# A change to a kernel

A Trainium2 kernel in Tile. Each change is traced through the code before it is run; then its result is given, and at the end why.

## The inputs

From the reference program:

~~~python
D_MODEL = 1024
BATCH = 1
SEQ = 1024
DEPTH = 1
DEC_BATCH = 8
DEC_SEQ = 16
PAST_LEN = 512
CHUNK = 64
BAND_CHUNKS = 8
WINDOW = BAND_CHUNKS * CHUNK
ATT_HEADS = 16
ATT_HEAD_DIM = 64
ATT_WIDTH = ATT_HEADS * ATT_HEAD_DIM
MAX_REL = 256
SSD_WIDTH = 2 * D_MODEL
SSD_HEAD_DIM = 64
SSD_HEADS = SSD_WIDTH // SSD_HEAD_DIM
SSD_GROUPS = 4
SSD_STATE = 128
CONV_WIDTH = 4
CONV_CH = SSD_WIDTH + 2 * SSD_GROUPS * SSD_STATE
N_BRANCH = 2
EPS = 1e-6
IN_SIZES = (ATT_WIDTH, ATT_WIDTH, ATT_WIDTH, ATT_WIDTH, SSD_WIDTH, CONV_CH, SSD_HEADS, N_BRANCH * D_MODEL)
IN_DIM = sum(IN_SIZES)
IN_SPLITS = tuple(int(v) for v in np.cumsum(IN_SIZES)[:-1])
kernel_name = "hybrid_chunkband_ssd_streaming_step"
_drawn_inputs = setup_inputs
def setup_inputs(seed: int = 0) -> dict:
    key = jax.random.key(seed)
    ks = jax.random.split(key, 32)
    f32 = jnp.float32
    rows = min(WINDOW, PAST_LEN)
    nrm = lambda k, shp, sc: jax.random.normal(k, shp, f32) * sc
    dt0 = jnp.exp(jax.random.uniform(ks[20], (DEPTH, SSD_HEADS), f32, np.log(1e-3), np.log(1e-1)))
    return {
        "x_prompt": nrm(ks[0], (BATCH, SEQ, D_MODEL), 1.0),
        "x_sample": nrm(ks[1], (DEC_BATCH, DEC_SEQ, D_MODEL), 1.0),
        "c_prompt": nrm(ks[2], (BATCH, D_MODEL), 1.0),
        "c_sample": nrm(ks[3], (DEC_BATCH, D_MODEL), 1.0),
        "cache_k": nrm(ks[4], (DEPTH, DEC_BATCH, rows, ATT_HEADS, ATT_HEAD_DIM), 1.0),
        "cache_v": nrm(ks[5], (DEPTH, DEC_BATCH, rows, ATT_HEADS, ATT_HEAD_DIM), 1.0),
        "state_conv": nrm(ks[6], (DEPTH, DEC_BATCH, CONV_WIDTH - 1, CONV_CH), 1.0),
        "state_ssm": nrm(ks[7], (DEPTH, DEC_BATCH, SSD_HEADS, SSD_HEAD_DIM, SSD_STATE), 0.5),
        "norm_g": 1.0 + nrm(ks[8], (DEPTH, D_MODEL), 0.02),
        "w_ada": nrm(ks[9], (DEPTH, D_MODEL, 3 * D_MODEL), 0.5 * D_MODEL ** -0.5),
        "b_ada": nrm(ks[10], (DEPTH, 3 * D_MODEL), 0.01),
        "w_in": nrm(ks[11], (DEPTH, D_MODEL, IN_DIM), D_MODEL ** -0.5),
        "q_norm_g": 1.0 + nrm(ks[12], (DEPTH, ATT_HEAD_DIM), 0.02),
        "k_norm_g": 1.0 + nrm(ks[13], (DEPTH, ATT_HEAD_DIM), 0.02),
        "rel_bias": nrm(ks[14], (DEPTH, ATT_HEADS, 2 * MAX_REL + 1), 0.1),
        "w_att_proj": nrm(ks[15], (DEPTH, ATT_WIDTH, D_MODEL), ATT_WIDTH ** -0.5),
        "conv_w": nrm(ks[16], (DEPTH, CONV_WIDTH, CONV_CH), CONV_WIDTH ** -0.5),
        "conv_b": nrm(ks[17], (DEPTH, CONV_CH), 0.01),
        "dt_bias": dt0 + jnp.log(-jnp.expm1(-dt0)),
        "a_log": jnp.log(jax.random.uniform(ks[18], (DEPTH, SSD_HEADS), f32, 1.0, 16.0)),
        "d_skip": 1.0 + nrm(ks[19], (DEPTH, SSD_HEADS), 0.1),
        "ssd_norm_g": 1.0 + nrm(ks[21], (DEPTH, SSD_WIDTH), 0.02),
        "w_ssd_proj": nrm(ks[22], (DEPTH, SSD_WIDTH, D_MODEL), SSD_WIDTH ** -0.5),
        "w_out": nrm(ks[23], (DEPTH, D_MODEL, D_MODEL), D_MODEL ** -0.5),
    }
def setup_inputs(seed=0):
    import zlib
    import numpy as np
    out = dict(_drawn_inputs(seed))
    spreads = {}
    factors = {'cache_k': 8.0,
     'cache_v': 7.56,
     'q_norm_g': 8.0,
     'k_norm_g': 2.81,
     'rel_bias': 8.0,
     'conv_b': 3.789,
     'd_skip': 4.985,
     'ssd_norm_g': 8.0}
    for name, (base, spread) in spreads.items():
        noise = np.random.default_rng([zlib.crc32(name.encode()), seed]).standard_normal(out[name].shape)
        drawn = base * np.exp(spread * noise) if base else spread * noise
        out[name] = __import__('jax').numpy.asarray(drawn.astype(out[name].dtype))
    for name, factor in factors.items():
        out[name] = (out[name] * factor).astype(out[name].dtype)
    return out
~~~

## The kernel

This version passes the check below. Parts that the changes do not touch are left out, as marked.

~~~python
from contextlib import ExitStack
import concourse.bass as bass
import concourse.tile as tile
from concourse import mybir
from concourse._compat import with_exitstack
F32 = mybir.dt.float32
F32R = mybir.dt.float32r
AF = mybir.ActivationFunctionType
ALU = mybir.AluOpType
P = 128
D = 1024
KT = D // P
NP = 1024
NB = 8
NS = 16
NT = NP + NB * NS
G3 = NT // 3
NH = 16
HD = 64
NU = NH // 2
NPAIR = 16
NG = 4
PPG = NPAIR // NG
NCV = 24
HALO = 3
RW = HALO + NP + NB * (HALO + NS)
EPS = 1e-6
AHEAD = 2
GATED = (0, 1, 2, 4, 5, 6, 8, 9, 10, 13)
BIG = -1e30
COLS = 53184
QCOLS = 1024
VCOLS = 6 * 1024
RCOLS = 16 * NT + 4 * 1024 + 1280 + 32
FCOLS = COLS - RCOLS - QCOLS - VCOLS
NQ = 3 * P
C_ID, C_U, C_UB, C_ONE, C_BLK, C_BM, C_SEL, C_S4, C_BM4 = 0, 128, 256, 384, 512, 640, 648, 680, 712
NCONST = 716
PARAMS = [("norm_g", KT), ("b_ada", 24), ("conv_w", NCV * 4), ("conv_b", NCV), ("qk_g", 2), ("dskip", NPAIR),
          ("ssd_g", NPAIR), ("dt_bias", 32), ("a_log", 32)]
NPAR = sum(w for _, w in PARAMS)
class NoSlot(Exception):
    pass
class Arena:
    def __init__(self, base, cols):
        self.base = base
        self.cols = cols
        self.live = {}
        self.freed = []
        self.clock = 0
    def set_layout(self, start, spec):
        slots = {}
        at = start
        for tag, n, size in spec:
            slots[tag] = []
            for _ in range(n):
                slots[tag].append((at, size))
                at += size
        assert at <= self.cols, at
        return slots
    def alloc(self, slots, tag, cols):
        best = None
        for at, size in slots[tag]:
            assert cols <= size, (tag, cols, size)
            if any(a < at + size and at < a + s for a, s in self.live.items()):
                continue
            age = 0
            for a, s, t in self.freed:
                if a < at + size and at < a + s:
                    age = max(age, t)
            if best is None or age < best[0]:
                best = (age, at, size)
        if best is None:
            raise NoSlot(f"{tag}: {sorted(self.live.items())}")
        _, at, size = best
        self.live[at] = size
        return at
    def release(self, at):
        size = self.live.pop(at)
        self.clock += 1
        self.freed = [(a, s, t) for a, s, t in self.freed if not (at <= a and a + s <= at + size)]
        self.freed.append((at, size, self.clock))
class Buf:
    def __init__(self, arena, at, cols):
        self.arena, self.at, self.cols = arena, at, cols
        v = arena.base[:, at:at + cols]
        if v.dtype == F32R:
            self.r, self.ap = v, v.bitcast(F32)
        else:
            self.ap = v
    def free(self):
        self.arena.release(self.at)
@with_exitstack
def trunk_kernel(ctx: ExitStack, tc: tile.TileContext, h):
    nc = tc.nc
    sb = ctx.enter_context(tc.tile_pool(name="sb", bufs=1))
    psd = ctx.enter_context(tc.tile_pool(name="psd", bufs=2, space=bass.MemoryType.PSUM))
    psg = ctx.enter_context(tc.tile_pool(name="psg", bufs=4, space=bass.MemoryType.PSUM))
    pss = ctx.enter_context(tc.tile_pool(name="pss", bufs=1, space=bass.MemoryType.PSUM))
    drp = ctx.enter_context(tc.tile_pool(name="drp", bufs=1, space=bass.MemoryType.DRAM))
    base = sb.tile([P, FCOLS], F32, name="arena")
    arena = Arena(base, FCOLS)
    rbase = sb.tile([P, RCOLS], F32R, name="rarena")
    rarena = Arena(rbase, RCOLS)
    class Part:
        def __init__(self, name, cols, side):
            self.name, self.cols, self.side = name, cols, side
            self.arena, self.pool = Arena(None, cols), None
        def phase(self, name, dtype):
            assert not self.arena.live
            self.close()
            with tc.using_default_side(self.side):
                self.pool = tc.tile_pool(name=f"{self.name}_{name}", bufs=1)
                self.arena.base = self.pool.__enter__().tile([P, self.cols], dtype, name=f"{self.name}a_{name}")
        def close(self):
            if self.pool is not None:
                self.pool.__exit__(None, None, None)
    qpart, vpart = Part("q", QCOLS, "left"), Part("v", VCOLS, "right")
    qarena, varena = qpart.arena, vpart.arena
    q_phase, v_phase = qpart.phase, vpart.phase
    ctx.callback(qpart.close)
    ctx.callback(vpart.close)
    uid = [0]
    def nm(s):
        uid[0] += 1
        return f"{s}{uid[0]}"
    def pg(cols=512):
        return psg.tile([P, 512], F32, tag="g", name=nm("g"))[:, :cols]
    fixed = [0]
    def fix(cols):
        a = fixed[0]
        fixed[0] += cols
        return base[:, a:a + cols]
    cst = fix(NCONST)
    cpar = fix(NPAR)
    par, at = {}, 0
    for n, w in PARAMS:
        par[n] = cpar[:, at:at + w]
        at += w
    sel_r = rbase[:, RCOLS - 32:]
    silc = fix(KT * 32)
    modt = fix(24 * 9)
    amod = fix(KT * 9)
    cwh, cbh = par["conv_w"], par["conv_b"]
    nega = fix(32)
    eps1 = fix(1)
    fixed[0] = (fixed[0] + 31) // 32 * 32
    ident = cst[:, C_ID:C_ID + P]
    upper = cst[:, C_U:C_U + P]
    upperb = cst[:, C_UB:C_UB + P]
    ones = cst[:, C_ONE:C_ONE + P]
    blk = cst[:, C_BLK:C_BLK + P]
    bmask = cst[:, C_BM:C_BM + NB]
    sel = cst[:, C_SEL:C_SEL + 32]
    sel4 = cst[:, C_S4:C_S4 + 9]
    s4i = cst[:, C_S4:C_S4 + 32]
    bmask4 = cst[:, C_BM4:C_BM4 + 4]
    H0 = 0
    W0 = H0 + 16 * NT
    Z0 = fixed[0] + 2 * 1024
    XW = 3 * 288 + 2 * 256
    L_RAW = arena.set_layout(fixed[0], [("raw", 2, 1024)])
    L_ATT = arena.set_layout(Z0, [("Q", 1, 18 * P), ("T", 5, NT), ("S", 8, 640), ("U", 2, 640), ("K", 4, 512), ("q", 2, 256), ("d", 2, 256),
                                  ("p", 2, 128), ("n", 2, 36 + 3 * 16), ("t", 4, 14)])
    L_ATT["Z"] = L_ATT["T"][2:]
    L_SSD = arena.set_layout(Z0, [("X", 1, XW), ("R", 2, 1184), ("t", 8, 36), ("pad", 1, 576), ("T", 9, NT), ("Y", 1, 1184), ("H", 1, 1024),
                                  ("g", 3, G3)])
    L_HEAD = dict(L_SSD, T=[x for x in L_SSD["T"] if x[0] + x[1] <= Z0 + 7 * NT], Y=[])
    L_START = arena.set_layout(Z0, [("T", 11, NT), ("ada", 5, 1024), ("e", 2, 256), ("t", 2, 40)])
    L_TAIL = arena.set_layout(Z0, [("T", 15, NT)])
    L_SM = arena.set_layout(Z0 + 15 * NT, [("e", 2, 384)])
    L_H = rarena.set_layout(H0, [("h", 16, NT)])
    L_W = rarena.set_layout(W0, [("w", 4, 1024)])
    L_WA = rarena.set_layout(W0, [("w", 2, 1024)])
    L_QR = rarena.set_layout(W0 + 2 * 1024, [("q", 3, 1024)])
    L_Q = qarena.set_layout(0, [("q", 1, 1024)])
    L_ST = rarena.set_layout(W0 + 4 * 1024, [("b", 4, P), ("s", 2, P), ("x", 2, 2 * P)])
    L_W3 = varena.set_layout(0, [("w", 2, 3 * 1024)])
    L_QS = qarena.set_layout(0, [("ada", 1, 1024)])
    L_VA = varena.set_layout(0, [("ada", 6, 1024)])
    L_VT = varena.set_layout(0, [("T", 5, 1184)])
    v_open = [False]
    def alloc(lay, tag, cols):
        if lay is L_Q:
            try:
                return alloc(L_QR, tag, cols)
            except NoSlot:
                pass
        if lay is L_SSD and tag == "H":
            try:
                return Buf(qarena, qarena.alloc(L_QS, "ada", cols), cols)
            except NoSlot:
                pass
        if lay is L_Q or lay is L_QS:
            return Buf(qarena, qarena.alloc(lay, tag, cols), cols)
        if lay is L_W3 or lay is L_VT or lay is L_VA:
            return Buf(varena, varena.alloc(lay, tag, cols), cols)
        if lay is L_H or lay is L_W or lay is L_WA or lay is L_QR or lay is L_ST:
            return Buf(rarena, rarena.alloc(lay, tag, cols), cols)
        if (lay is L_SSD or lay is L_HEAD or lay is L_TAIL) and tag == "T" or lay is L_HEAD and tag == "Y":
            if v_open[0]:
                try:
                    return alloc(L_VT, "T", cols)
                except NoSlot:
                    pass
        return Buf(arena, arena.alloc(lay, tag, cols), cols)
    q_phase("start", F32)
    v_phase("start", F32)
    blocked = [""]
    def walloc(lay, tag, cols):
        while True:
            try:
                return alloc(lay, tag, cols)
            except NoSlot as x:
                blocked[0] = str(x)
                yield None
    x0_ = Z0
    xv = []
    for w in (288, 288, 288, 256, 256):
# ... lines 220 to 224 left out
    late = tc.keep_in_program_order
    att_d = drp.tile([NU, P, NT], F32, name="att_d")
    y_d = drp.tile([NPAIR, P, NT], F32, name="y_d")
    acs_d = drp.tile([32, NT], F32, name="acs_d")
    eacs_d = drp.tile([32, NT], F32, name="eacs_d")
    dt_d = drp.tile([64, NT], F32, name="dt_d")
    gate_d = drp.tile([16, P, NT], F32, name="gate_d")
    def rsqrt_small(v):
        nc.gpsimd.memset(v[2], -0.5)
        nc.gpsimd.tensor_tensor(v[1], v[0], v[2], ALU.pow)
        for _ in range(2):
            nc.gpsimd.tensor_tensor(v[2], v[1], v[1], ALU.mult)
            nc.gpsimd.tensor_tensor(v[2], v[2], v[0], ALU.mult)
            nc.gpsimd.tensor_scalar(v[2], v[2], -0.5, 1.5, ALU.mult, ALU.add)
            nc.gpsimd.tensor_tensor(v[1], v[1], v[2], ALU.mult)
# ... lines 240 to 243 left out
    def job(*raw):
        jobs.append([len(parts) + i for i in range(len(raw))])
        parts.extend(raw)
    def w_ahead():
        while not hold[0] and loaded[0] < len(parts) and len(wraw) < 2:
            b = alloc(L_RAW, "raw", 1024)
            dma(b.ap, parts[loaded[0]])
            wraw[loaded[0]] = b
            loaded[0] += 1
    def w_split(i, keep=lambda x: x):
        n = len(jobs[i])
        if i not in wsplit:
            lay = L_W3 if n == 3 else L_WA if 1 < i < jobs_att[0] else L_W
            hi = alloc(lay, "w", n * 1024)
# ... lines 258 to 264 left out
        w_ahead()
        b = wraw.pop(jobs[i][j])
        c = slice(j * 1024, (j + 1) * 1024)
        keep(nc.scalar.activation(hi.r[:, c], b.ap, AF.Copy))
# ... lines 269 to 272 left out
    def w_left(i):
        return i < len(jobs) and (i not in wsplit or wsplit[i][2] < len(jobs[i]))
    def get_w(i):
        while w_left(i):
            w_split(i)
        return wsplit[i][:2]
    def w_wait(i):
        while w_left(i):
            try:
                w_split(i)
            except NoSlot as x:
                blocked[0] = str(x)
                yield None
        return wsplit[i][:2]
    def w_next(i):
        if w_left(i + 1):
            try:
                w_split(i + 1)
            except NoSlot:
                pass
    def w_done(i):
        hi, lo, _ = wsplit.pop(i)
        hi.free()
        lo.free()
# ... lines 297 to 308 left out
    def dense(ops, evict, nk=KT, outs=1, last=False, wide=False, order=(0, 1, 2), other=False):
# ... lines 310 to 312 left out
        def mm(ps, o, g, k, parts=(0, 1)):
            tok = slice(g * G3, (g + 1) * G3)
            wc = slice((k * outs + o) * P, (k * outs + o + 1) * P)
            kh, kl = ops[k]
            if 0 in parts:
                nc.tensor.matmul(ps, hi.r[:, wc], kh.r[:, tok], start=k == 0, stop=False)
                nc.tensor.matmul(ps, hi.r[:, wc], kl.r[:, tok], start=False, stop=False)
            if 1 in parts:
                nc.tensor.matmul(ps, lo.r[:, wc], kh.r[:, tok], start=False, stop=k == nk - 1)
        for o in range(outs):
            if wide or (last and o == outs - 1):
                if wide or other:
                    acc = [pg(G3) for _ in range(3)]
                else:
                    sp = pss.tile([P, 2, 512], F32, tag="s", name=nm("s"))
                    acc = [psd.tile([P, G3], F32, tag="d", name=nm("d")) for _ in range(2)] + [sp[:, 0, :G3]]
# ... lines 329 to 343 left out
            for g in order:
                if g == 2 and att_left[0] == 0:
                    ps = pss.tile([P, 2, 512], F32, tag="s", name=nm("s"))[:, 0, :G3]
                else:
                    ps = psd.tile([P, G3], F32, tag="d", name=nm("d"))
# ... lines 349 to 358 left out
    def dense_tok(evict):
# ... lines 360 to 362 left out
        for t in range(9):
            ps = psd.tile([P, NQ], F32, tag="d", name=nm("d"))
# ... lines 365 to 387 left out
    def ada_load(k):
        ws = [alloc(L_VA if 2 < k < 6 else L_QS if (k, i) == (2, 1) else L_START, "ada", 1024) for i in range(2)]
        for i, w in enumerate(ws):
            dma(w.ap, h["wada1"][k][:, i * 1024:(i + 1) * 1024])
        wada.append(ws)
# ... lines 393 to 428 left out
    def mod_cols(ps, w, width, late=late):
        for k in range(KT):
            j = k % 4
            c, o = divmod(k, KT // len(w))
            o *= width
            late(nc.tensor.matmul(ps[32 * j:32 * j + 32, :], s3[:, k, :], w[c].ap[:, o:o + width], start=k < 4, stop=k >= 4,
                                  tile_position=(0, 32 * j)))
    def mod_sum(p2, me, js, late=late):
        for i, j in enumerate(js):
            late(nc.tensor.matmul(p2[:, 9 * i:9 * i + 9], me[:, i * P:(i + 1) * P], sel4, start=True, stop=True))
    def mod_bias(p2, js, late=late):
        for i, j in enumerate(js):
            late(nc.vector.tensor_scalar(m3[:, j, :], p2[:, 9 * i:9 * i + 9], par["b_ada"][:, j:j + 1], None, ALU.add))
    ms = {}
    def mod_a(k):
        w = wada[k]
        ps = pg(256)
        me = ms[k] = alloc(L_START, "e", 256)
        mod_cols(ps, w, 256)
        for x in w:
            x.free()
        late(nc.scalar.activation(me.ap, ps, AF.Copy))
        if k + 6 < KT:
            ada_load(k + 6)
    p2s = {}
    def mod_b(k):
        p2 = p2s[k] = pg(18)
        me = ms.pop(k)
        mod_sum(p2, me.ap, (k, 8 + k))
        me.free()
    def mod_c(k):
        p2 = p2s.pop(k)
        mod_bias(p2, (k,))
        late(nc.vector.tensor_scalar(a3[:, k, :], p2[:, 9:18], par["b_ada"][:, 8 + k:9 + k], par["norm_g"][:, k:k + 1], ALU.add, ALU.mult))
    def samples(x):
        return x.ap[:, NP:].rearrange("p (b q) -> p b q", q=NS)
    def norm_x(k, eng):
        x = xs_in[k]
        late(eng.tensor_tensor(x.ap, x.ap, rbc.ap, ALU.mult))
    ht = {}
    def h_samples(k):
        x, t = xs_in[k], alloc(L_START, "T", NT)
        ht[k] = t
        ts_ = samples(t)
        late(nc.vector.tensor_tensor(ts_, samples(x), a3[:, k, 1:].unsqueeze(2).to_broadcast([P, NB, NS]), ALU.mult))
        late(nc.vector.tensor_tensor(ts_, ts_, m3[:, k, 1:].unsqueeze(2).to_broadcast([P, NB, NS]), ALU.add))
    def h_high(k, cuts=(slice(0, NP),), full=True):
        x, t = xs_in[k], ht[k]
        for c in cuts:
            late(nc.scalar.activation(hhi[k].r[:, c], x.ap[:, c], AF.Identity, scale=a3[:, k, 0:1], bias=m3[:, k, 0:1]))
        if full:
            late(nc.scalar.activation(t.ap[:, :NP], x.ap[:, :NP], AF.Identity, scale=a3[:, k, 0:1], bias=m3[:, k, 0:1]))
        else:
            late(nc.vector.tensor_scalar(t.ap[:, :NP], x.ap[:, :NP], a3[:, k, 0:1], m3[:, k, 0:1], ALU.mult, ALU.add))
        late(nc.scalar.activation(hhi[k].r[:, NP:], t.ap[:, NP:], AF.Copy))
        x.free()
    def h_low(k):
        late(nc.vector.tensor_tensor(hlo[k].r, ht[k].ap, hhi[k].ap, ALU.subtract))
        ht.pop(k).free()
    first = []
    w01 = []
    def start_mm(k, wpart, hop, units=(0, 1)):
        for i in units:
            if i and wpart:
                continue
            n = 64 if i else P
            for g in range(3):
                late(nc.tensor.matmul(first[3 * i + g], w01[i][wpart].r[:, k * n:k * n + n], hop[k].r[:, groups[g]],
                                      start=k == 0 and wpart == 0 and hop is hhi, stop=k == KT - 1 and hop is hlo))
# ... lines 498 to 506 left out
    for _ in range(2):
# ... lines 508 to 510 left out
    for _ in range(2):
# ... lines 512 to 529 left out
        ps = pg(G3)
# ... lines 531 to 540 left out
    for ps, tok in zip(rp, groups):
# ... lines 542 to 544 left out
    sp = pss.tile([P, 2, 512], F32, tag="s", name=nm("s"))
    for i in range(6):
        first.append(sp[:, i, :G3] if i < 2 else psd.tile([P, G3], F32, tag="d", name=nm("d")) if i < 4 else pg(G3))
# ... lines 548 to 575 left out
    def ev_z(z):
        def ev(o, g, tok, ps):
            nc.scalar.activation(z.ap[:, tok], ps, AF.Tanh, scale=0.5)
            nc.vector.scalar_tensor_tensor(z.ap[:, tok], z.ap[:, tok], 1.0, ps, ALU.add, ALU.mult)
        return ev
# ... lines 581 to 587 left out
    clock = [0.0]
    credit = [0.0]
    urgent, paced = [], []
    def ready(cond):
        while not cond():
            yield -1.0
    def until(t):
        while clock[0] < t:
            yield -1.0
    def pause(t):
        yield from until(clock[0] + t)
    def stored(*bufs):
        def wait():
            yield from pause(9000)
            for b in bufs:
                b.free()
        urgent.append(wait())
    def step(lst):
        for g in list(lst):
            try:
                c = next(g)
            except StopIteration:
                lst.remove(g)
                return True
            if c is not None and c >= 0:
                clock[0] += c
                credit[0] -= c
                return True
        return False
    def run(items):
        idle = 0
        for dgen, up, pp, ratio in items:
            urgent.extend(up)
            paced.extend(pp)
            while True:
# ... lines 623 to 634 left out
                else:
                    clock[0] += 100.0
                    idle += 1
                    assert idle < 1000, "stuck " + blocked[0]
        while urgent or paced:
            if step(urgent) or step(paced):
                idle = 0
            else:
                clock[0] += 100.0
                idle += 1
                assert idle < 1000, "stuck " + blocked[0]
    def token_sums(w32, rows, s, dst):
        ps = pg(G3)
        for g in range(3):
            nc.tensor.matmul(ps[32 * g:32 * g + 32, :], w32, s.ap[:, g * G3:(g + 1) * G3], start=True, stop=True,
                             tile_position=(0, 32 * g))
        nc.scalar.activation(s.ap[:96, :G3], ps[:96, :], AF.Copy)
        yield 1280
        for g in range(3):
            dma(dst[:, g * G3:(g + 1) * G3], s.ap[32 * g:32 * g + rows, :G3])
        s.free()
    def rsqrt_dram(d0, d1, nrow, width, b):
        n = nrow * 9
        v = [b.ap[:, i * n:(i + 1) * n] for i in range(3)]
        yield from pause(2300)
        dma(v[0], d0.rearrange("a b -> (a b)").rearrange("(p j) -> p j", p=P))
        nc.gpsimd.tensor_scalar(v[0], v[0], 1.0 / width, EPS, ALU.mult, ALU.add)
        rsqrt_small(v)
        yield from pause(6500 + 220 * n)
        dma(d1.rearrange("a b -> (a b)").rearrange("(p j) -> p j", p=P), v[1])
        b.free()
        yield from pause(2300)
    sfree = [0.0]
    zs = {0: z_first}
    def attention(u):
        st = {"n": 0}
        lay = L_ATT
        big = "Z" if u == NU - 1 else "T"
        def dense_gen():
# ... lines 674 to 677 left out
            def ev(t, ps):
                c = qk.ap[:, 2 * t * P:2 * (t + 1) * P]
                nc.scalar.activation(c, ps[:, :2 * P], AF.Copy)
                s = alloc(lay, "q", 2 * P)
                nc.scalar.activation(s.ap, ps[:, :2 * P], AF.Square)
                nc.vector.tensor_copy(v.ap[:, t * P:(t + 1) * P], ps[:, 2 * P:])
                nc.vector.tensor_reduce(nb.ap[:, 4 * t:4 * t + 4], s.ap.rearrange("p (h d) -> p h d", d=HD), mybir.AxisListType.X, ALU.add)
                s.free()
                st["n"] = t + 1
            yield from dense_tok(ev)
            dma(h["out_v"][u], v.ap[:, 512:])
            if u == NU - 1:
                v_phase("ssd", F32)
                v_open[0] = True
                return
            z = zs[u + 1] = yield from walloc(lay, "Z" if u + 1 == NU - 1 else "T", NT)
            yield from dense(hops, ev_z(z))
        def prelude():
            bias = []
            for i, (t0, n) in enumerate(((0, 4), (4, 4), (8, 1))):
                yield from ready(lambda: st["n"] >= t0 + n)
                qk, nb = st["qk"], st["nb"]
                yield from pause(1300)
                w = 4 * n
                ss = nb.ap[:, 4 * t0:4 * t0 + w]
                v = [ss] + [nb.ap[:, 36 + j * 16:36 + j * 16 + w] for j in range(2)]
                nc.gpsimd.tensor_scalar(ss, ss, 1.0 / HD, EPS, ALU.mult, ALU.add)
                rsqrt_small(v)
                x = qk.ap[:, 2 * t0 * P:2 * (t0 + n) * P].rearrange("p (h d) -> p h d", d=HD)
                nc.gpsimd.tensor_tensor(x, x, v[1].unsqueeze(2).to_broadcast([P, w, HD]), ALU.mult)
                yield from pause(2600 + 190 * w + 640 * n)
                if i == 0:
# ... lines 710 to 720 left out
                if i < 2:
                    tok = slice(t0 * P, (t0 + n) * P)
                    for j, (hi, lo) in enumerate(((qh, ql), (kh, kl))):
                        g = par["qk_g"][:, j:j + 1]
                        ps = pg()
                        for s in range(n):
                            o = (2 * (t0 + s) + j) * P
                            nc.tensor.transpose(ps[:, s * P:(s + 1) * P], qk.ap[:, o:o + P], ident)
                        nc.scalar.activation(hi.r[:, tok], ps, AF.Copy, scale=g)
# ... lines 730 to 734 left out
                else:
                    ps = pg(2 * P)
                    for j in range(2):
                        nc.tensor.transpose(ps[:, j * P:(j + 1) * P], qk.ap[:, (16 + j) * P:(17 + j) * P], ident)
                    q4 = qd.ap.rearrange("p (b e s) -> p b e s", e=2, s=NS)
                    for e in range(2):
                        hs = slice(HD * e, HD * e + HD)
                        nc.scalar.activation(q4[hs, :, e, :], ps[hs, :P].rearrange("p (b s) -> p b s", s=NS), AF.Copy,
                                             scale=par["qk_g"][hs, 0:1])
                    nc.scalar.activation(ko.ap[:, 512:], ps[:, P:], AF.Copy, scale=par["qk_g"][:, 1:2])
                    yield 218
# ... lines 746 to 750 left out
                    st["sm"] = ko, qd, q4
                    st["z"] = zs[u]
                    st["left"] = 2
                    st["t"] = clock[0] + 800
        def done():
            st["left"] -= 1
            att_left[0] -= 1
            if st["left"] == 0:
                dma(att_d[u], st["z"].ap)
                for n in ("z", "v"):
                    st[n].free()
        def exps(p, sm_, e):
            nc.scalar.activation(p, p, AF.Exp, bias=sm_[:, 4 + e:5 + e], scale=-1.0, accum_out=sm_[:, 6 + e:7 + e])
            nc.vector.reciprocal(sm_[:, 8 + e:9 + e], sm_[:, 6 + e:7 + e])
            nc.vector.tensor_scalar(p, p, sm_[:, 8 + e:9 + e], None, ALU.mult)
        def negated(p, least, ps, bap):
            late(nc.vector.tensor_tensor_reduce(p, ps, bap, -1.0, 3.0e38, ALU.add, ALU.min, least))
        def transposed(p, pt, nt):
            for j in range(0, nt, 4):
                n = min(4, nt - j)
                ps = pg()
                for s in range(n):
                    nc.tensor.transpose(ps[:, s * P:(s + 1) * P], p.ap[:, (j + s) * P:(j + s + 1) * P], ident)
                if j == 0:
                    nc.scalar.activation(pt.ap[:, j * P:(j + n) * P], ps[:, :n * P], AF.Copy)
                else:
                    nc.vector.tensor_copy(pt.ap[:, j * P:(j + n) * P], ps[:, :n * P])
            p.free()
        def prompt():
            yield from ready(lambda: "left" in st)
            yield from until(st["t"])
            qh, ql, kh, kl = st["ops"]
            v, z, bias = (st[n] for n in ("v", "z", "bias"))
            prev = None
            for m in range(9):
                n = min(m, 4) + 1
                np_ = min(m - 1, 4) + 1
                pr, pts = [], []
                if m < 8:
                    for e in range(2):
                        pr.append([(yield from walloc(lay, "S", 640)), 0])
                    sm_ = yield from walloc(lay, "t", 14)
                    cols = [(0, 320), (320, 320)] if n == 5 else [(0, n * P)]
                    qs = slice(m * P, m * P + P)
                    for a, (c, w) in enumerate(cols):
                        yield from until(sfree[0])
                        ps = pss.tile([P, 2, 512], F32, tag="s", name=nm("s"))
                        kk = slice((m + 1 - n) * P + c, (m + 1 - n) * P + c + w)
                        for i, (x, y) in enumerate(((qh, kh), (qh, kl), (ql, kh))):
                            for e in range(2):
                                hs = slice(HD * e, HD * e + HD)
                                nc.tensor.matmul(ps[:, e, :w], x.r[hs, qs], y.r[hs, kk], start=i == 0, stop=i == 2)
                        for e in range(2):
                            b = bias[e].ap[:, (5 - n) * P + c:(5 - n) * P + c + w]
                            least = sm_.ap[:, 2 * a + e:2 * a + e + 1] if n == 5 else sm_.ap[:, 4 + e:5 + e]
                            negated(pr[e][0].ap[:, c:c + w], least, ps[:, e, :w], b)
                        yield 3 * (w / 2.27 + 10)
                        sfree[0] = clock[0] + 2 * (w + 160) + 300
                    if n == 5:
                        nc.vector.tensor_tensor(sm_.ap[:, 4:6], sm_.ap[:, 0:2], sm_.ap[:, 2:4], ALU.min)
                    for e in range(2):
                        exps(pr[e][0].ap[:, :n * P], sm_.ap, e)
                        pr[e][1] = clock[0] + 3800 + 700 * e
                    sm_.free()
                if m == 7:
                    for x in st["ops"]:
                        x.free()
                    for b in bias:
                        b.free()
                if m:
                    for e in range(2):
                        pt = yield from walloc(lay, "S", 640)
                        yield from until(prev[e][1])
                        transposed(prev[e][0], pt, np_)
                        pts.append(pt)
                        yield 109 * np_
                    yield from pause(1100)
                    ps = pg(P)
                    for j in range(np_):
                        for e in range(2):
                            vc = (m - np_ + j) * P + e * HD
                            nc.tensor.matmul(ps[e * HD:e * HD + HD, :], v.ap[:, vc:vc + HD], pts[e].ap[:, j * P:(j + 1) * P],
                                             start=j == 0, stop=j == np_ - 1)
                    for x in pts:
                        x.free()
                    ms = slice((m - 1) * P, m * P)
                    nc.vector.scalar_tensor_tensor(z.ap[:, ms], ps, 0.5, z.ap[:, ms], ALU.mult, ALU.mult)
                    yield 2 * np_ * 103 + 200
                prev = pr
            done()
        def sample():
            yield from ready(lambda: "left" in st)
            ko, qdb, qd = st["sm"]
            qd = qdb.ap.rearrange("p (b c) -> p b c", c=2 * NS)
            ks = ko.ap[:, 512:]
            v, z = (st[n] for n in ("v", "z"))
            for bg in range(2):
                bs = yield from walloc(lay, "U", 640)
                dma(bs.ap, h["bias_s"][u, bg])
                kcs, vcs = [], []
                for i in range(4):
                    kc = yield from walloc(lay, "K", 512)
                    dma(kc.ap, h["kc"][u, 4 * bg + i])
                    kcs.append(kc)
                p = yield from walloc(lay, "U", 640)
                sm_ = yield from walloc(lay, "t", 14)
                yield from pause(4500)
                yield from until(sfree[0])
                ps = pss.tile([P, 2, 512], F32, tag="s", name=nm("s"))
                sv = ps.rearrange("p a c -> p (a c)")
                for i in range(4):
                    rw = slice(32 * i, 32 * i + 32)
                    late(nc.tensor.matmul(ps[rw, 0, :], qd[:, 4 * bg + i], kcs[i].ap, start=True, stop=True, tile_position=(0, 32 * i)))
                for i in range(4):
                    rw = slice(32 * i, 32 * i + 32)
                    nc.tensor.matmul(ps[rw, 1, :P], qd[:, 4 * bg + i], ks, start=True, stop=True, tile_position=(0, 32 * i))
                for x in kcs:
                    x.free()
                negated(p.ap, sm_.ap[:, 4:5], sv[:, :640], bs.ap)
                exps(p.ap, sm_.ap, 0)
                sm_.free()
                bs.free()
                yield 1400
                sfree[0] = clock[0] + 1800
                tp = clock[0] + 4000
                for i in range(4):
                    vc = yield from walloc(lay, "K", 512)
                    dma(vc.ap, h["vc"][u, 4 * bg + i])
                    vcs.append(vc)
                pt = yield from walloc(lay, "U", 640)
                yield from until(tp)
                transposed(p, pt, 5)
                yield 550
                yield from pause(1800)
                po = pg(P)
                for j in range(5):
                    for i in range(4):
                        mv = vcs[i].ap[:, j * P:(j + 1) * P] if j < 4 else v.ap[:, NP:]
                        late(nc.tensor.matmul(po[32 * i:32 * i + 32, :], pt.ap[:, j * P + 32 * i:j * P + 32 * i + 32], mv,
                                              start=j == 0, stop=j == 4, tile_position=(0, 32 * i)))
                for x in vcs:
                    x.free()
                pt.free()
                os_ = yield from walloc(lay, "p", P)
                nc.scalar.activation(os_.ap, po, AF.Copy)
                yield 1400
                yield from pause(700)
                pt2 = pg(P)
                nc.tensor.transpose(pt2, os_.ap, ident)
                os_.free()
                pv_ = pt2.rearrange("p (b e s) -> p b e s", e=2, s=NS)
                for e in range(2):
                    hs = slice(e * HD, (e + 1) * HD)
                    c = slice(NP + 64 * bg, NP + 64 * bg + 64)
                    nc.vector.scalar_tensor_tensor(
                        z.ap[hs, c].rearrange("p (b s) -> p b s", s=NS), pv_[hs, :, e, :], 0.5,
                        z.ap[hs, c].rearrange("p (b s) -> p b s", s=NS), ALU.mult, ALU.mult)
                yield 110
            ko.free()
            qdb.free()
            done()
        return dense_gen(), [prelude()], [prompt(), sample()], 0.95
    def conv_gen(i, lay, res):
        r = yield from walloc(lay, "R", RW)
# ... lines 915 to 920 left out
        def ev(o, g, tok, ps):
            if g < 2:
                nc.scalar.activation(r.ap[:, HALO + g * G3:HALO + (g + 1) * G3], ps, AF.Copy)
            else:
                n = NP - 2 * G3
                nc.scalar.activation(r.ap[:, HALO + 2 * G3:HALO + NP], ps[:, :n], AF.Copy)
                nc.scalar.activation(rs[:, :, HALO:], ps[:, n:].rearrange("p (b c) -> p b c", c=NS), AF.Copy)
        yield from dense(hops, ev)
        def conv():
# ... lines 930 to 951 left out
            y.free()
            res.append((x, clock[0] + 1700))
        urgent.append(conv())
    dts = {}
    def dt_gen():
# ... lines 957 to 960 left out
        yield from pause(3000)
        ps = pg()
        for c in range(9):
            nc.tensor.matmul(ps[:, c * 32:(c + 1) * 32], d.ap[:64, c * P:(c + 1) * P], s4i[:64], start=True, stop=True)
# ... lines 965 to 978 left out
        for n in range(17, 0, -2):
            nc.vector.scalar_tensor_tensor(a, a, 2.0 / n, e if n > 1 else y, ALU.add, ALU.mult)
            yield from pause(400)
        nc.vector.tensor_scalar(x, x, 0.0, None, ALU.max)
        nc.vector.tensor_tensor(dt, x, a, ALU.add)
        nc.scalar.activation(nega, par["a_log"], AF.Exp)
# ... lines 985 to 1024 left out
    def gate_dense(**how):
        i = ngate[0]
        ngate[0] += 1
        def ev(o, g, tok, ps):
            t = yield from walloc(L_SSD, "g", G3)
            nc.scalar.activation(t.ap, ps, AF.Tanh, scale=0.5)
            store(gate_d[i][:, tok], t.ap)
            stored(t)
        yield from dense(hops, ev, **how)
    grp = {}
    def group_dense(g, lay):
        res = grp[g] = {"b": [], "c": [], "sq": None, "st": None}
        yield from conv_gen(16 + g, lay, res["b"])
        yield from conv_gen(20 + g, lay, res["c"])
# ... lines 1039 to 1067 left out
    def ssd(p):
        st = {}
        g = p // PPG
        lay = L_SSD
# ... lines 1072 to 1087 left out
            def evz(o, g_, tok, ps):
                nc.scalar.activation(z.ap[:, tok], ps, AF.Tanh, scale=0.5)
                nc.vector.scalar_tensor_tensor(z.ap[:, tok], z.ap[:, tok], 1.0, ps, ALU.add, ALU.mult)
# ... lines 1091 to 1123 left out
        def main():
# ... lines 1125 to 1169 left out
            def masked(q):
                t = alloc(L_ST, "x", 2 * P)
                i = 2 * (q % 2)
                nc.gpsimd.tensor_tensor(t.r.rearrange("p (b n) -> p b n", n=P), xs[q // 2].ap.unsqueeze(1).to_broadcast([P, 2, P]),
                                        bmask4[:, i:i + 2].unsqueeze(2).to_broadcast([P, 2, P]), ALU.mult)
                return t
# ... lines 1176 to 1270 left out
            if p % PPG == PPG - 1:
# ... lines 1272 to 1275 left out
                r0 = drp.tile([1, NT], F32, name=nm("ya"))
                r1 = res["r"] = drp.tile([1, NT], F32, name=nm("yb"))
# ... lines 1278 to 1283 left out
    def gates_dense():
        n = 16 - len(GATED)
        for i in range(n):
            yield from gate_dense(last=i == n - 1)
    def split(t, ops):
        hi = yield from walloc(L_H, "h", NT)
        lo = yield from walloc(L_H, "h", NT)
        nc.scalar.activation(hi.r, t.ap, AF.Copy)
        yield from pause(900)
        nc.vector.tensor_tensor(lo.r, t.ap, hi.ap, ALU.subtract)
        t.free()
        ops.append((hi, lo))
    att_ops, out_ops = [], []
    ssd_ops = [[] for _ in range(NG)]
    def att_prep():
        yield from ready(lambda: ssd_all[NPAIR])
        for u in range(NU):
            t = yield from walloc(L_TAIL, "T", NT)
            dma(t.ap, att_d[u])
            yield from pause(3000)
            urgent.append(split(t, att_ops))
    def gate_loads():
        yield from ready(lambda: len(att_ops) >= NU - 1)
        for i in range(16):
            t = yield from walloc(L_TAIL, "T", NT)
            dma(t.ap, gate_d[i])
            gates.append(t)
            yield from pause(5000 if i < 2 else 10500)
# ... lines 1312 to 1328 left out
    def att_dense():
        for c in range(8):
            def ev(o, g, tok, ps, c=c):
                while len(gates) <= c:
                    blocked[0] = "gates"
                    yield None
                x = gates[c].ap[:, tok]
                nc.vector.scalar_tensor_tensor(x, x, 1.0, ps, ALU.add, ALU.mult)
            yield from dense(att_ops, ev, last=c == 7, wide=c == 0, other=True)
    def ssd_dense(g):
        for cp in range(4):
            def ev(o, g_, tok, ps, cp=cp):
                c = 2 * cp + o
                t = alloc(L_SM, "e", G3)
                nc.vector.scalar_tensor_tensor(t.ap, gates[8 + c].ap[:, tok], 1.0, ps, ALU.add, ALU.mult)
                nc.vector.tensor_tensor(gates[c].ap[:, tok], gates[c].ap[:, tok], t.ap, ALU.add)
                t.free()
                if g == NG - 1 and g_ == 2:
                    gates[8 + c].free()
                    urgent.append(split(gates[c], out_ops))
# ... lines 1349 to 1392 left out
    def head_dense():
        yield from group_dense(0, L_HEAD)
# ... lines 1395 to 1407 left out
def kernel(**inputs):
# ... lines 1409 to 1413 left out
    def lay(a):
        return np.ascontiguousarray(a)
    def kblock(w, c0, n):
        kt = w.shape[0] // P
        return w[:, c0:c0 + n].reshape(kt, P, n).transpose(1, 0, 2).reshape(P, kt * n)
    def cmaj(v):
        return v.reshape(-1, P).T
# ... lines 1421 to 1430 left out
        .reshape(KT, P, 256).transpose(1, 0, 2).reshape(P, 2048) for k in range(KT)]))
# ... lines 1432 to 1463 left out
    ar["qk_g"] = lay(np.stack([np.tile(f["q_norm_g"][0], 2), np.tile(f["k_norm_g"][0], 2)], 1))
# ... lines 1465 to 1492 left out
    ar["dt_bias"] = lay(np.tile(f["dt_bias"][0][None], (P, 1)))
    ar["a_log"] = lay(np.tile(f["a_log"][0][None], (P, 1)))
# ... lines 1495 to 1500 left out
    same = (i[:, None] // NS) == (i[None, :] // NS)
# ... lines 1502 to 1512 left out
    for n, a in ar.items():
        arrays[f"in_{n}_dram"] = a
        h[n] = nc.dram_tensor(f"in_{n}_dram", a.shape, mybir.dt.from_np(a.dtype), kind="ExternalInput").ap()
    outs = {"out_y": (KT, P, NT), "out_k": (NU, P, 640), "out_v": (NU, P, 640), "out_conv": (NCV, P, 9 * HALO),
            "out_hp": (NPAIR, P, P), "out_hs": (NPAIR, P, NB * P)}
    for n, s in outs.items():
        h[n] = nc.dram_tensor(f"{n}_dram", s, F32, kind="ExternalOutput").ap()
# ... lines 1520 to 1534 left out
    hs = r["out_hs_dram"].reshape(NPAIR, P, NB, P).transpose(2, 0, 3, 1)
# ... lines 1536 to 1538 left out
~~~

## The check

Each version is built for the chip and then run in the instruction-level simulator with its race detector on. The run must end, and the outputs must be finite and agree with the reference within bounds. A version can fail by a data race, a semaphore race, a deadlock, NaN or inf, wrong values, a read of memory that it has not written, or a refusal by the build. The simulator fills memory that was never written with NaN and refuses most reads of bytes that still belong to an earlier tile. Tile gives a tile its slot at its first write; tiles of one tag take their slots in the order in which the code first writes them, while other ready work may be reordered; a deadlock over slots is found when the kernel is built. The race detector takes semaphore waits and drains, with what follows from them, as order. Queue order serves between TensorE's matmuls and transposes, except in the row-tile case below; on another engine it does not order a compute instruction's write after an earlier compute instruction's read, whatever the distance. It also counts as data races, when nothing orders them, two engines on one PSUM bank and 32-partition quadrant, reads included; two matmuls from different row tiles of one tiling mode into one bank and quadrant; and two Pool instructions in which different Q7 cores both read or both write the same 16 partitions, the cores being counted from each operand's start partition. A wait on an engine's compute instruction covers its earlier compute instructions. Most reads of SBUF or PSUM bytes last written under another tensor's name are refused, padding included.

## Change 1, to the kernel above

~~~diff
--- before.py
+++ after.py
@@ -160,7 +160,7 @@
     Z0 = fixed[0] + 2 * 1024
     XW = 3 * 288 + 2 * 256
     L_RAW = arena.set_layout(fixed[0], [("raw", 2, 1024)])
-    L_ATT = arena.set_layout(Z0, [("Q", 1, 18 * P), ("T", 5, NT), ("S", 8, 640), ("U", 2, 640), ("K", 4, 512), ("q", 2, 256), ("d", 2, 256),
+    L_ATT = arena.set_layout(Z0, [("Q", 1, 18 * P), ("T", 5, NT), ("S", 9, 640), ("U", 2, 640), ("K", 4, 512), ("q", 1, 256), ("d", 2, 256),
                                   ("p", 2, 128), ("n", 2, 36 + 3 * 16), ("t", 4, 14)])
     L_ATT["Z"] = L_ATT["T"][2:]
     L_SSD = arena.set_layout(Z0, [("X", 1, XW), ("R", 2, 1184), ("t", 8, 36), ("pad", 1, 576), ("T", 9, NT), ("Y", 1, 1184), ("H", 1, 1024),
@@ -781,62 +781,81 @@
             yield from until(st["t"])
             qh, ql, kh, kl = st["ops"]
             v, z, bias = (st[n] for n in ("v", "z", "bias"))
-            prev = None
-            for m in range(9):
+            probs, pts, tpt = {}, {}, {}
+            def weigh(j):
+                po = pg(P)
+                n = min(j, 4) + 1
+                for i in range(n):
+                    for e in range(2):
+                        vc = (j + 1 - n + i) * P + e * HD
+                        late(nc.tensor.matmul(po[e * HD:e * HD + HD, :], v.ap[:, vc:vc + HD], pts[j][e].ap[:, i * P:(i + 1) * P],
+                                              start=i == 0, stop=i == n - 1))
+                for x in pts.pop(j):
+                    x.free()
+                return po, 2 * n * 103 + 200
+            def gated(j, po):
+                ms = slice(j * P, (j + 1) * P)
+                nc.vector.scalar_tensor_tensor(z.ap[:, ms], po, 0.5, z.ap[:, ms], ALU.mult, ALU.mult)
+            for m in range(10):
                 n = min(m, 4) + 1
-                np_ = min(m - 1, 4) + 1
-                pr, pts = [], []
+                po = None
                 if m < 8:
+                    pr = []
                     for e in range(2):
-                        pr.append([(yield from walloc(lay, "S", 640)), 0])
+                        pr.append((yield from walloc(lay, "S", 640)))
                     sm_ = yield from walloc(lay, "t", 14)
-                    cols = [(0, 320), (320, 320)] if n == 5 else [(0, n * P)]
+                    yield from until(max(sfree[0], tpt.get(m - 2, 0.0)))
+                    ps = pss.tile([P, 2, 512], F32, tag="s", name=nm("s"))
+                    cols = [(0, 426, ps)] if n == 5 else [(0, n * P, ps)]
+                    if n == 5:
+                        cols.append((426, 214, pg(428).rearrange("p (e c) -> p e c", e=2)))
                     qs = slice(m * P, m * P + P)
-                    for a, (c, w) in enumerate(cols):
-                        yield from until(sfree[0])
-                        ps = pss.tile([P, 2, 512], F32, tag="s", name=nm("s"))
+                    cost = 0
+                    for c, w, pt in cols:
                         kk = slice((m + 1 - n) * P + c, (m + 1 - n) * P + c + w)
                         for i, (x, y) in enumerate(((qh, kh), (qh, kl), (ql, kh))):
                             for e in range(2):
                                 hs = slice(HD * e, HD * e + HD)
-                                nc.tensor.matmul(ps[:, e, :w], x.r[hs, qs], y.r[hs, kk], start=i == 0, stop=i == 2)
+                                late(nc.tensor.matmul(pt[:, e, :w], x.r[hs, qs], y.r[hs, kk], start=i == 0, stop=i == 2))
+                        cost += 3 * (w / 2.27 + 10)
+                    if m > 1:
+                        po, more = weigh(m - 2)
+                        cost += more
+                    for a, (c, w, pt) in enumerate(cols):
                         for e in range(2):
                             b = bias[e].ap[:, (5 - n) * P + c:(5 - n) * P + c + w]
                             least = sm_.ap[:, 2 * a + e:2 * a + e + 1] if n == 5 else sm_.ap[:, 4 + e:5 + e]
-                            negated(pr[e][0].ap[:, c:c + w], least, ps[:, e, :w], b)
-                        yield 3 * (w / 2.27 + 10)
-                        sfree[0] = clock[0] + 2 * (w + 160) + 300
+                            negated(pr[e].ap[:, c:c + w], least, pt[:, e, :w], b)
+                    yield cost
+                    sfree[0] = clock[0] + 2 * (n * P + 160) + 300
                     if n == 5:
                         nc.vector.tensor_tensor(sm_.ap[:, 4:6], sm_.ap[:, 0:2], sm_.ap[:, 2:4], ALU.min)
                     for e in range(2):
-                        exps(pr[e][0].ap[:, :n * P], sm_.ap, e)
-                        pr[e][1] = clock[0] + 3800 + 700 * e
+                        exps(pr[e].ap[:, :n * P], sm_.ap, e)
+                    probs[m] = pr, clock[0] + 3800
                     sm_.free()
+                else:
+                    yield from until(tpt[m - 2])
+                    po, cost = weigh(m - 2)
+                    yield cost
+                if po is not None:
+                    gated(m - 2, po)
                 if m == 7:
                     for x in st["ops"]:
                         x.free()
                     for b in bias:
                         b.free()
-                if m:
+                if 0 < m < 9:
+                    n = min(m - 1, 4) + 1
+                    pts[m - 1] = []
+                    pr, t0 = probs.pop(m - 1)
                     for e in range(2):
                         pt = yield from walloc(lay, "S", 640)
-                        yield from until(prev[e][1])
-                        transposed(prev[e][0], pt, np_)
-                        pts.append(pt)
-                        yield 109 * np_
-                    yield from pause(1100)
-                    ps = pg(P)
-                    for j in range(np_):
-                        for e in range(2):
-                            vc = (m - np_ + j) * P + e * HD
-                            nc.tensor.matmul(ps[e * HD:e * HD + HD, :], v.ap[:, vc:vc + HD], pts[e].ap[:, j * P:(j + 1) * P],
-                                             start=j == 0, stop=j == np_ - 1)
-                    for x in pts:
-                        x.free()
-                    ms = slice((m - 1) * P, m * P)
-                    nc.vector.scalar_tensor_tensor(z.ap[:, ms], ps, 0.5, z.ap[:, ms], ALU.mult, ALU.mult)
-                    yield 2 * np_ * 103 + 200
-                prev = pr
+                        yield from until(t0 + 700 * e)
+                        transposed(pr[e], pt, n)
+                        pts[m - 1].append(pt)
+                        yield 109 * n
+                    tpt[m - 1] = clock[0] + 1100
             done()
         def sample():
             yield from ready(lambda: "left" in st)
~~~

### Trace

1. The hunks, in order.
   - `L_ATT`: "S" goes from 8 to 9 slots of 640 columns and "q" from 2 to 1 of 256. Every tag after "S" moves.
   - `prompt()` gains `probs`, `pts`, `tpt`, a helper `weigh(j)` (one "g" PSUM tile, late matmuls over `v` and `pts[j]`, frees of the S buffers) and `gated(j, po)` (VectorE write into `z`).
   - The loop runs to `range(10)`. The value product for block m-2 now sits in trip m.
   - The scores of a five-block trip were two `pss` tiles of 320 columns per head. They are now 426 columns per head in the `pss` tile and 214 per head in `pg(428)`, viewed as `p e c`.
   - Score matmuls become `late`. The `negated` calls come after all score matmuls and `weigh`.
   - Trips 8 and 9 have an `else` branch. The transposes of block m-1 run under `0 < m < 9`.

2. Space.
   - `fixed[0]` is 716 + 250 + 256 + 216 + 72 + 32 + 1 = 1543, rounded up to 1568, so `Z0` = 3616.
   - The new `L_ATT` is 2304 + 5760 + 5760 + 1280 + 2048 + 256 + 512 + 256 + 168 + 56 = 18400 columns, ending at 22016.
   - `RCOLS` = 18432 + 4096 + 1280 + 32 = 23840, so `FCOLS` = 53184 - 23840 - 1024 - 6144 = 22176.
   - In bytes the end is 88064 against 88704, and `assert at <= self.cols` holds. The pool sizes themselves do not change.

3. Does one "q" slot suffice? The printed user is `s = alloc(lay, "q", 2 * P)` in `ev`, closed by `s.free()` in the same call with no yield between. The arena then hands the same bytes out again, and Tile's tracking of the base tile orders the accesses. Other users could only stand in left-out lines.

4. Do the S slots suffice for one head?
   - Trip 4 holds `probs[3]` (2) and `pts[2]` (2), and allocates `pr` (2): 6 in all.
   - `weigh(2)` frees 2. The transposes add one `pt` before `p.free()` returns one, so the peak there is 5.
   - Two biases and a 640-column `ko` would make 9, if they use tag "S"; their allocations are in left-out lines. The old peak was 5 + 3 = 8, so the growth by one slot matches.
   - At trip 7 the biases are freed before the transposes.
   - Overlap with the next head depends on left-out prelude and run lines, so no fault follows from printed code.

5. Trips by hand.
   - m = 0: `tpt.get(-2, 0.0)` gives 0.0, `po` stays None, and `probs[0]` is set.
   - m = 1: no weigh. `probs.pop(0)` is transposed with n = 1, and `pts[0]` and `tpt[0]` are set.
   - m = 2: `weigh(0)` has n = 1, then `gated(0, po)`.
   - m = 5: `weigh(3)` has n = 4, and `vc` starts at (3 + 1 - 4) * 128 = 0, which is right.
   - m = 8: the `else` waits for `tpt[6]`, set in trip 7, and runs `weigh(6)`. Then `probs.pop(7)` is transposed.
   - m = 9: `tpt[7]` exists, and `weigh(7)` and `gated(7, po)` finish `z`.
   - All eight blocks are covered once before `done()`. The `n` in `weigh` is local, so the caller's `n` is intact for `exps`.

6. Column split for n = 5, m = 4. The chunks are `(0, 426)` and `(426, 214)`, adding to 640. Key slices are 0:426 and 426:640, and the bias slices use the same `c`. Minima go to `sm_` columns 0, 1 and 2, 3, and the combining `ALU.min` reads 0:2 and 2:4. Indices agree. The 426 columns are 1704 bytes, inside a 2048-byte bank, and each head of the `pss` tile starts at its own bank because 512 fp32 values are one bank.

7. The second chunk's tile is `pg(428).rearrange("p (e c) -> p e c", e=2)`. `pg` gives a `[P, 512]` tile, one bank. Head 0 has columns 0:214 and head 1 has columns 214:428, both on all 128 partitions. So the two heads now share one bank and all four quadrants. Can their matmuls meet?
   - The operands are `x.r[hs, qs]` and `y.r[hs, kk]` with `hs = slice(HD * e, HD * e + HD)`. Head 0 reads partitions 0 to 63 and head 1 reads 64 to 127.
   - The Trainium skill's TensorE page says the row part of a tile position follows from where the operands start in SBUF. These are row tiles 0 and 64 of the same K = 64 mode.
   - The loop order is i outside, e inside: e=0, e=1, e=0, e=1, and so on. Neighbouring matmuls alternate between the row tiles and write the same bank and quadrants.
   - `late` only keeps program order on the TensorE queue. No instruction of another engine stands between them that one could wait on; `negated` comes after all six and after `weigh`.
   - The Trainium skill's PSUM page states that different row tiles may not access one bank at the same time, that software must synchronise them, and that two such writes raised the collision error on the chip. Queue order does not serve across row tiles.
   - The old code used `ps[:, e, :w]` of a `[P, 2, 512]` tile, one bank per head, so the same alternation was harmless. The first chunk still is. The second chunk is an unordered pair of writes, first met at m = 4 of the first head.

8. The accumulate bits of the same tile, taken in issue order.
   - i=0, e=0 with `start=True` clears the bank's bits, writes columns 0:214 and sets their bits.
   - i=0, e=1 with `start=True` clears the whole bank in those quadrants, head 0's bits included, and writes 214:428.
   - i=1, e=0 with `start=False` finds clear bits and overwrites the `qh`·`kh` product with `qh`·`kl`. i=2 then adds `ql`·`kh`.
   - Head 0's last 214 score columns keep only correction terms. The PSUM page describes exactly this for two groups open in one bank. By that page the values on the chip would be finite and wrong for m = 4 to 7, a second fault at the same place.

9. `weigh` for the same sharing. Heads write `po[e * HD:e * HD + HD, :]` from full 128-partition operands: different column tiles, disjoint quadrants, one row tile. Each head's start clears only its own two quadrants. This closes.

10. Other order. `pts` buffers are freed after the matmuls that read them are traced, and the next writer of those bytes is tracked on the base tile. `gated` reads one PSUM input and writes SBUF, legal for VectorE. A trip holds at most two "g" tiles in this section, out of four, and each gets its reader in the same trip. No slot cycle follows from the printed lines.

11. Weighing. Step 7 and step 8 are both certain from trip 4 on. The simulator's race detector should meet the row-tile pair as the matmuls run. The forecast is a data race by a PSUM bank shared across row tiles, with wrong values behind it.

Verdict before the run: it fails with a data race (chance of passing: 3 in 100).

### Result

The version failed with a data race.

~~~text
PsumBankConflict: PSUM bank conflict (core 0): PE WRITE(g64_1180) and the earlier PE WRITE(g64_1180) both use PSUM bank 3, partitions 0-31, and nothing orders them: the earlier instruction is PE instruction #674 and engine PE is only synchronized with PE instructions through #632. PSUM collision: two Tensor Engine matmuls from different row tiles (stationary operands at SBUF partitions 0 and 64, tiling mode 64x128) write the same PSUM bank quadrant (partitions 0-127 and 0-127) without ordering. The PE array runs different row tiles of one tiling mode concurrently; on trn2 this is NRT error 1004 (PSUM_COLLISION) at 4 or more fp32 columns per matmul and silently wrong sums at 1-2 columns.
Prior Instruction I-1187 :  PE Matmult out=[dt.float32@g64_1180_set:[[512, 128], [1, 214]]] in=[dt.float32r@rarena_70_set+21930:[[23840, 64], [1, 214]], dt.float32r@rarena_70_set+23040:[[23840, 64], [1, 128]]] start_tensor_calc=True stop_tensor_calc=False tile_size=(64, 128) tile_position=(0, 0) 
Current Instruction I-1188 :  PE Matmult out=[dt.float32@g64_1180_set+214:[[512, 128], [1, 214]]] in=[dt.float32r@rarena_70_set+1547690:[[23840, 64], [1, 214]], dt.float32r@rarena_70_set+1548800:[[23840, 64], [1, 128]]] start_tensor_calc=True stop_tensor_calc=False tile_size=(64, 128) tile_position=(64, 0) 
~~~

## Trying a fix

Steps 7 and 8 found this fault: `g64_1180` is the `pg(428)` tile, and I-1187 and I-1188 are its head 0 and head 1 matmuls at columns 0 and 214, from row tiles 0 and 64 in bank 3. A repair must supply one bank per head.

~~~diff
--- before.py
+++ after.py
@@ -807,7 +807,8 @@
                     yield from until(max(sfree[0], tpt.get(m - 2, 0.0)))
                     ps = pss.tile([P, 2, 512], F32, tag="s", name=nm("s"))
-                    cols = [(0, 426, ps)] if n == 5 else [(0, n * P, ps)]
+                    both = [ps[:, e, :] for e in range(2)]
+                    cols = [(0, 426, both)] if n == 5 else [(0, n * P, both)]
                     if n == 5:
-                        cols.append((426, 214, pg(428).rearrange("p (e c) -> p e c", e=2)))
+                        cols.append((426, 214, [pg(214) for _ in range(2)]))
                     qs = slice(m * P, m * P + P)
                     cost = 0
@@ -817,5 +818,5 @@
                             for e in range(2):
                                 hs = slice(HD * e, HD * e + HD)
-                                late(nc.tensor.matmul(pt[:, e, :w], x.r[hs, qs], y.r[hs, kk], start=i == 0, stop=i == 2))
+                                late(nc.tensor.matmul(pt[e][:, :w], x.r[hs, qs], y.r[hs, kk], start=i == 0, stop=i == 2))
                         cost += 3 * (w / 2.27 + 10)
                     if m > 1:
@@ -826,5 +827,5 @@
                             b = bias[e].ap[:, (5 - n) * P + c:(5 - n) * P + c + w]
                             least = sm_.ap[:, 2 * a + e:2 * a + e + 1] if n == 5 else sm_.ap[:, 4 + e:5 + e]
-                            negated(pr[e].ap[:, c:c + w], least, pt[:, e, :w], b)
+                            negated(pr[e].ap[:, c:c + w], least, pt[e][:, :w], b)
                     yield cost
                     sfree[0] = clock[0] + 2 * (n * P + 160) + 300
~~~

Each head's 214 columns now have a bank to themselves, so row tiles 0 and 64 no longer meet there and neither `start` clears the other's bits. A five-block trip takes three "g" tiles of four before `negated` reads any, and only `po` stays open over a yield, so even two overlapping prompts need four. PSUM size and arena slots are unchanged. The main risk is a slot deadlock with left-out users of "g", or a hidden second fault. Chance of passing: 83 in 100.

The patched version passed the check.

The pass confirms that with one bank per head the build finds no slot deadlock and the race and value comparison are clean; no chip ran the patched version. It cures the fault and keeps the 426 and 214 split and the delayed value product, giving up one more "g" tile in a five-block trip. "A repair must supply one bank per head" is too strong: running one head's whole group after the other's, with a real wait between, would also serve.

## Why change 1 failed

Queue order does not serve between TensorE writes from different row tiles of one tiling mode into one bank and quadrant; the check, the message and the Trainium skill's PSUM page all say so. Before the change, `ps[:, e, :w]` of a `[P, 2, 512]` tile kept the heads in separate banks. A chip would be harmed: the PSUM page measured error 1004 at four or more fp32 columns. The failing version was not run on one.

The trace in hindsight. The forecast was right, and step 7 decided it. The column sums in step 2 recount to 22016 against 22176. Steps 3 and 4 rested partly on left-out prelude and run lines; the patched version leaves the `L_ATT` line alone, so its pass settles the slot doubts for the build and the simulator. Step 8's second fault follows from the PSUM page. No run shows it, since the check stopped earlier, and the patched version does not have it, because each head's group has its own bank.

To carry over. When a change packs the outputs of several matmuls into one PSUM tile, compare the start partitions of their operands. If these lie in different row tiles of one tiling mode and the outputs share a 32-partition quadrant, give each its own bank, or put a real wait between the writes; separate columns and queue order do not serve. Two interleaved groups with `start=True` in one bank and quadrant also lose sums, so a wait alone does not save those.
